# A change to a kernel

A Trainium2 kernel in Tile. Each change is traced through the code before it is run; then its result is given, and at the end why.

## The inputs

From the reference program:

~~~python
D_MODEL = 1024
BATCH = 1
SEQ = 1024
DEPTH = 1
ATT_HEADS = 8
ATT_KV_HEADS = 2
ATT_HEAD_DIM = 64
ATT_GROUP = ATT_HEADS // ATT_KV_HEADS
ATT_Q_DIM = ATT_HEADS * ATT_HEAD_DIM
ATT_KV_DIM = ATT_KV_HEADS * ATT_HEAD_DIM
WINDOW = 128
ATT_BLOCK = 128
ROPE_DIM = ATT_HEAD_DIM // 4
ROPE_THETA = 500000.0
GLA_HEADS = 4
GLA_KEY_DIM = D_MODEL // 2
GLA_VAL_DIM = D_MODEL
GLA_DK = GLA_KEY_DIM // GLA_HEADS
GLA_DV = GLA_VAL_DIM // GLA_HEADS
GLA_GATE_RANK = 16
GLA_GATE_NORM = 16.0
GLA_CHUNK = 64
N_EXPERTS = 16
EXPERT_FF = D_MODEL
CAPACITY_FACTOR = 2
PLE_DIM = 256
EPS = 1e-6
IN_SIZES = (ATT_Q_DIM, ATT_KV_DIM, ATT_KV_DIM,
            GLA_KEY_DIM, GLA_KEY_DIM, GLA_VAL_DIM, GLA_VAL_DIM,
            GLA_GATE_RANK, GLA_GATE_RANK, D_MODEL, D_MODEL)
IN_DIM = ATT_Q_DIM + 2 * ATT_KV_DIM + 2 * GLA_KEY_DIM + 2 * GLA_VAL_DIM + 2 * GLA_GATE_RANK + 2 * D_MODEL
kernel_name = "hybrid_swa_gla_ecmoe_block"
_drawn_inputs = setup_inputs
def setup_inputs(seed: int = 0) -> dict:
    key = jax.random.key(seed)
    ks = jax.random.split(key, 32)
    f32 = jnp.float32
    L, D = DEPTH, D_MODEL
    def w(k, shape, fan_in):
        return jax.random.normal(k, shape, f32) * (fan_in ** -0.5)
    def gain(k, shape):
        return 1.0 + 0.1 * jax.random.normal(k, shape, f32)
    x = jax.random.normal(ks[0], (BATCH, SEQ, D), f32)
    p = jax.random.normal(ks[1], (L, BATCH, SEQ, PLE_DIM), f32)
    offsets = jax.random.randint(ks[2], (BATCH, 1), 0, 1024, dtype=jnp.int32)
    positions = jnp.arange(SEQ, dtype=jnp.int32)[None, :] + offsets
    return {
        "x": x,
        "p": p,
        "positions": positions,
        "norm_mix": gain(ks[3], (L, D)),
        "w_in": w(ks[4], (L, D, IN_DIM), D),
        "gla_gate_up_fwd": w(ks[5], (L, GLA_GATE_RANK, GLA_KEY_DIM), GLA_GATE_RANK),
        "gla_gate_bias_fwd": 1.0 + 0.5 * jax.random.normal(ks[6], (L, GLA_KEY_DIM), f32),
        "gla_gate_up_bwd": w(ks[7], (L, GLA_GATE_RANK, GLA_KEY_DIM), GLA_GATE_RANK),
        "gla_gate_bias_bwd": 1.0 + 0.5 * jax.random.normal(ks[8], (L, GLA_KEY_DIM), f32),
        "attn_sink": 0.5 * jax.random.normal(ks[9], (L, ATT_HEADS), f32),
        "gla_norm": gain(ks[10], (L, GLA_VAL_DIM)),
        "w_branch_attn": w(ks[11], (L, ATT_Q_DIM, D), ATT_Q_DIM),
        "w_branch_gla": w(ks[12], (L, GLA_VAL_DIM, D), GLA_VAL_DIM),
        "w_out": w(ks[13], (L, D, D), D),
        "norm_ffn": gain(ks[14], (L, D)),
        "w_router": w(ks[15], (L, D, N_EXPERTS), D),
        "w_exp_gate": w(ks[16], (L, N_EXPERTS, D, EXPERT_FF), D),
        "w_exp_up": w(ks[17], (L, N_EXPERTS, D, EXPERT_FF), D),
        "w_exp_down": w(ks[18], (L, N_EXPERTS, EXPERT_FF, D), EXPERT_FF),
        "norm_ple": gain(ks[19], (L, D)),
        "w_ple_gate": w(ks[20], (L, D, D), D),
        "w_ple": w(ks[21], (L, PLE_DIM, D), PLE_DIM),
        "norm_final": gain(ks[22], (D,)),
    }
def setup_inputs(seed=0):
    import zlib
    import numpy as np
    out = dict(_drawn_inputs(seed))
    spreads = {}
    factors = {'attn_sink': 8.0, 'norm_ple': 3.221}
    for name, (base, spread) in spreads.items():
        noise = np.random.default_rng([zlib.crc32(name.encode()), seed]).standard_normal(out[name].shape)
        drawn = base * np.exp(spread * noise) if base else spread * noise
        out[name] = __import__('jax').numpy.asarray(drawn.astype(out[name].dtype))
    for name, factor in factors.items():
        out[name] = (out[name] * factor).astype(out[name].dtype)
    return out
~~~

## The kernel

This version passes the check below. Parts that the changes do not touch are left out, as marked.

~~~python
import math
from contextlib import ExitStack
import concourse.bass as bass
import concourse.tile as tile
from concourse import mybir
from concourse._compat import with_exitstack
F32 = mybir.dt.float32
F32R = mybir.dt.float32r
BF16 = mybir.dt.bfloat16
I32 = mybir.dt.int32
U8 = mybir.dt.uint8
AF = mybir.ActivationFunctionType
ALU = mybir.AluOpType
PSUM = bass.MemoryType.PSUM
DRAM = bass.MemoryType.DRAM
X = mybir.AxisListType.X
T = 1024
NT = 8
D = 1024
KC = 8
EPS = 1e-6
NE = 16
INV_FREQ = [float(500000.0 ** (-i / 8.0)) for i in range(8)]
C_QA, C_KA, C_QG, C_KG, C_VG, C_RG, C_Z, C_GA, C_GG = 0, 512, 768, 1280, 1792, 2816, 3840, 3872, 4896
# ... lines 25 to 31 left out
):
# ... lines 33 to 37 left out
    norm_ple, w_pg, w_ple = norm_ple[0], w_pg[0], w_ple[0]
    out = out[0]
    def pool(name, bufs=1, side=None, space=None):
        kw = {}
        if side:
            kw["side"] = side
        if space is not None:
            kw["space"] = space
        if space != DRAM:
            kw["reuse_waits"] = "tile"
        return tc.tile_pool(name=name, bufs=bufs, **kw)
    def dump(name, ap):
        if dbg is not None and name in dbg:
            nc.sync.dma_start(dbg[name], ap)
    const = ctx.enter_context(pool("const"))
    small = ctx.enter_context(pool("small", bufs=3))
    dram = ctx.enter_context(pool("dram", space=DRAM))
    ps = ctx.enter_context(pool("ps", bufs=2, space=PSUM))
    wraw = ctx.enter_context(pool("wraw", bufs=2))
    BUFS = {"mm": 2, "tr": 2, "a": 2, "b": 2}
    def bank(tag="mm"):
        return ps.tile([128, 512], F32, tag=tag, name="ps_" + tag, bufs=BUFS[tag])
    def bcast_row(ap1d, n):
        return bass.AP(tensor=ap1d.tensor, offset=ap1d.offset, ap=[[0, 128], [1, n]])
    def split(hi, lo, src, eng=nc.vector):
        return nc.scalar.copy(hi, src), eng.tensor_sub(lo, src, hi)
    def mm3(out_ps, sh, sl, mh, ml, start, stop):
        nc.tensor.matmul(out_ps, sh, mh, start=start, stop=False)
        nc.tensor.matmul(out_ps, sh, ml, start=False, stop=False)
        nc.tensor.matmul(out_ps, sl, mh, start=False, stop=stop)
    def rstd_of(ssum, n, n_col=1, sp=None):
        sp = sp or small
        eng = nc.vector
        shape = [128, n_col]
        v = sp.tile(shape, F32, name=f"rs_v{n_col}")
        eng.tensor_scalar(v, ssum, 1.0 / n, EPS, op0=ALU.mult, op1=ALU.add)
        y = sp.tile(shape, F32, name=f"rs_y{n_col}")
        t = sp.tile(shape, F32, name=f"rs_t{n_col}")
        eng.tensor_scalar(t.bitcast(I32), v.bitcast(I32), 1, None, op0=ALU.logical_shift_right)
        eng.tensor_scalar(y.bitcast(I32), t.bitcast(I32), -1.0, float(0x5F3759DF), op0=ALU.mult, op1=ALU.add)
        for c in (-3.0, -12.0, None):
# ... lines 79 to 83 left out
            if c is not None:
                eng.scalar_tensor_tensor(y, t, c, y, op0=ALU.add, op1=ALU.mult)
            else:
                eng.tensor_scalar(t, t, -0.5 / 4096, 1.5 / 16, op0=ALU.mult, op1=ALU.add)
                eng.tensor_mul(y, y, t)
        return y
    ident = const.tile([128, 128], F32, name="ident")
    nc.gpsimd.memset(ident, 1.0)
    nc.gpsimd.affine_select(ident, ident, pattern=[[1, 128]], compare_op=ALU.is_equal,
                            fill=0.0, base=0, channel_multiplier=-1)
    warm = const.tile([128, 1], F32, name="warm")
    nc.vector.memset(warm, 0.0)
    nc.scalar.activation(warm, warm, AF.Sin)
    sA = ExitStack()
    aT_pool = sA.enter_context(pool("aT", side="right"))
    aT_h = aT_pool.tile([128, KC, T], F32R, name="aT_h")
    aT_l = aT_pool.tile([128, KC, T], F32R, name="aT_l")
    sT = ExitStack()
    tmpc = sT.enter_context(pool("tmpc"))
    gst = tmpc.tile([32, 128], F32, name="gst")
    nc.scalar.dma_start(gst[0:8], gla_norm.rearrange("(c p) -> c p", p=128))
# ... lines 105 to 110 left out
    sinkb = const.tile([128, 8], F32, name="sinkb")
# ... lines 112 to 114 left out
    pt = bank("tr")
    nc.tensor.transpose(pt[:, 0:32], gst, ident[0:32, 0:32])
    nc.tensor.transpose(pt[:, 32:40], posf, ident[0:8, 0:8])
    cols = const.tile([128, 40], F32, name="cols")
    nc.vector.tensor_copy(cols, pt[:, 0:40])
    gnorm, nfcol, plcol, posc = cols[:, 0:8], cols[:, 16:24], cols[:, 24:32], cols[:, 32:40]
    cosT = const.tile([128, 8, 8], F32, name="cosT")
    sinT = const.tile([128, 8, 8], F32, name="sinT")
    jp = tmpc.tile([128, 128], I32, name="jp")
    nc.gpsimd.iota(jp, pattern=[[1, 128]], base=0, channel_multiplier=-1)
    bmask = const.tile([128, 128], U8, name="bmask")
    nc.vector.tensor_scalar(bmask, jp, 0.0, None, op0=ALU.is_lt)
    tri = const.tile([128, 128], BF16, name="tri")
    nc.vector.tensor_scalar(tri, jp, 0.0, None, op0=ALU.is_ge)
# ... lines 129 to 135 stand in the diff
    posT = const.tile([128, NT, NE], BF16, name="posT")
    sT.close()
    whl = ctx.enter_context(pool("whl", bufs=4))
    def piece(loads, kc=KC, n=256, hl=None, cuts=1, eng=nc.vector):
        raw = wraw.tile([128, kc, n], F32, tag="raw", name="raw")
        h, l = [(hl or whl).tile([128, kc, n], F32R, tag=x if hl else "hi", name=x) for x in ("wh", "wl")]
# ... lines 142 to 145 left out
        for i in range(cuts):
            ks = slice(i * kc // cuts, (i + 1) * kc // cuts)
            split(h[:, ks], l[:, ks], raw[:, ks], eng)
        return h, l
    def proj_tok(ps_ap, w, t, c0, n):
        tt = slice(t * 128, (t + 1) * 128)
        for k in range(KC):
            mm3(ps_ap, aT_h[:, k, tt], aT_l[:, k, tt], w[0][:, k, c0:c0 + n], w[1][:, k, c0:c0 + n],
                k == 0, k == KC - 1)
    def proj_T(ps_ap, w, half, c0, src=None, nk=KC):
        sh, sl = src or (aT_h, aT_l)
        tt = slice(half * 512, half * 512 + 512)
        for k in range(nk):
            mm3(ps_ap, w[0][:, k, c0:c0 + 128], w[1][:, k, c0:c0 + 128], sh[:, k, tt], sl[:, k, tt],
                k == 0, k == nk - 1)
    sZ = ExitStack()
    zp = sZ.enter_context(pool("zp"))
    em = zp.tile([128, 4, 2, 8], F32, name="em")
    sg_d = dram.tile([2, D, T], F32, name="sg_d")
    m1_d = dram.tile([D, T], F32, name="m1_d")
    oT_d = dram.tile([D, T], F32, name="oT_d")
    b_d = dram.tile([4, 4, 128, 512], F32, name="b_d")
    def gate_piece(g, q):
        base = (C_GA, C_GG)[g]
# ... lines 170 to 187 left out
    gp = sB.enter_context(pool("gp"))
    new_sg = lambda: gp.tile([128, 2, 512], F32, tag="sgr", name="sgr", bufs=2)
    kT_h = atA.tile([128, 2, T], F32R, name="kT_h", bufs=1)
    kT_l = atA.tile([128, T], F32R, name="kT_l", bufs=1)
    va = atA.tile([128, NT, 128], F32, name="va", bufs=1)
    identb = atA.tile([128, 128], BF16, name="identb", bufs=1)
    nc.vector.tensor_copy(identb, ident)
    amask = atA.tile([128, 2, 128], BF16, name="amask", bufs=1)
    nc.gpsimd.memset(amask, 0.0)
    nc.gpsimd.affine_select(amask[:, 0], amask[:, 0], pattern=[[1, 128]], compare_op=ALU.is_ge,
                            fill=-1e30, base=0, channel_multiplier=-1)
    nc.gpsimd.affine_select(amask[:, 1], amask[:, 1], pattern=[[-1, 128]], compare_op=ALU.is_ge,
                            fill=-1e30, base=0, channel_multiplier=1)
    nsink = atA.tile([128, 8], F32, name="nsink", bufs=1)
    nc.vector.tensor_scalar(nsink, sinkb, -1.0, None, op0=ALU.mult)
    def rope(dst, t, nh, pre):
        v = dst.rearrange("p (h d) -> p h d", d=64)
        t1, t2 = v[:, :, 0:8], v[:, :, 8:16]
        cs = cosT[:, t].unsqueeze(1).to_broadcast([128, nh, 8])
        sn = sinT[:, t].unsqueeze(1).to_broadcast([128, nh, 8])
# ... lines 208 to 213 left out
        nc.vector.tensor_add(t2, tm[2], tm[3])
    def kv_tile(t):
        pq = bank("mm")
        proj_tok(pq[:, 0:256], w_kv, t, 0, 256)
        nc.vector.tensor_copy(va[:, t], pq[:, 128:256])
# ... lines 219 to 224 stand in the diff
        for g in range(2):
            r, o = [slice(i * 64, i * 64 + 64) for i in (g, 1 - g)]
            nc.scalar.copy(kT_h[r, g, tt], pt[r, 0:128])
            nc.gpsimd.tensor_copy(kT_h[o, g, tt], kT_h[r, g, tt])
            nc.vector.tensor_sub(kT_l[r, tt], pt[r, 0:128], kT_h[r, g, tt])
    qts, qT, w_q = [], {}, []
    def q_proj(t):
        qt = qtp.tile([128, 512], F32, name="qt")
        pq = bank("b")
# ... lines 234 to 238 left out
        qts.append(qt)
    with pool("wqp") as wqp, pool("pro", bufs=2) as pro, pool("pro1") as pro1:
        nmix = gp.tile([128, D], F32, tag="sgr", name="nmix", bufs=2)
        ss = pro1.tile([128, NT], F32, name="ssx")
        xts = []
        def load_x(t):
            xt = pro.tile([128, D], F32, name="xt", bufs=4)
            nc.sync.dma_start(xt, x[t * 128:(t + 1) * 128])
            xts.append(xt)
        load_x(0)
        nc.sync.dma_start(nmix, bcast_row(norm_mix, D))
        w_kv = piece([(0, w_in[:, C_KA:C_KA + 256])], cuts=2, eng=nc.gpsimd)
        load_x(1)
        w_q.append(piece([(0, w_in[:, 0:256])], cuts=2))
        load_x(2)
        w_q.append(piece([(0, w_in[:, 256:512])], hl=wqp, cuts=2))
        load_x(3)
        rs = {}
        def norm_tile(t):
# ... lines 258 to 269 left out
            for g in range(2):
                pt = bank("tr")
                for c in range(4):
                    nc.tensor.transpose(pt[:, c * 128:(c + 1) * 128],
                                        a[:, (g * 4 + c) * 128:(g * 4 + c + 1) * 128], ident)
                sl = (slice(None), slice(g * 4, g * 4 + 4), slice(t * 128, (t + 1) * 128))
                split(aT_h[sl], aT_l[sl], pt.rearrange("p (c t) -> p c t", c=4))
        def rotary():
# ... lines 278 to 282 left out
            nc.vector.tensor_tensor(ang, posc.unsqueeze(2).to_broadcast([128, 8, 8]),
                                    invf.unsqueeze(1).to_broadcast([128, 8, 8]), op=ALU.mult)
            MAGIC = 12582912.0
            C1 = 6.28125
            C2 = float(int((2 * math.pi - C1) * 2 ** 20)) / 2 ** 20
            C3 = 2 * math.pi - C1 - C2
            nc.vector.tensor_scalar(nrd, ang, 1.0 / (2 * math.pi), MAGIC, op0=ALU.mult, op1=ALU.add)
            nc.vector.tensor_scalar(nrd, nrd, -MAGIC, None, op0=ALU.add)
            for c in (C1, C2, C3):
                nc.vector.scalar_tensor_tensor(ang, nrd, -c, ang, op0=ALU.mult, op1=ALU.add)
# ... lines 293 to 296 left out
            nc.vector.tensor_scalar(cosT, cosT, -2.0, 1.0, op0=ALU.mult, op1=ALU.add)
        norm_tile(0)
        norm_tile(1)
        rotary()
# ... lines 301 to 308 stand in the diff
    U = zu.tile([128, 2, 512], F32R, name="U")
    def z_proj():
        with pool("zw") as zw:
            wz = zw.tile([128, KC, 128], F32, name="wz")
# ... lines 313 to 316 left out
            wz_h = zw.tile([128, KC, 128], F32R, name="wz_h")
            wz_l = zw.tile([128, KC, 128], F32R, name="wz_l")
            split(wz_h, wz_l, wz)
            nc.gpsimd.memset(zT[96:128].bitcast(F32), 1.0)
            for half in range(2):
                pz = bank()
# ... lines 323 to 337 left out
            nc.gpsimd.iota(pidx, pattern=[[0, 1]], base=0, channel_multiplier=1)
# ... lines 339 to 348 left out
    with pool("lp") as lp:
        one = lp.tile([128, 128], F32, name="one")
        nc.gpsimd.memset(one, 1.0)
        for h in range(4):
# ... lines 353 to 366 left out
            for u in (3, 2, 1, 0):
                nc.vector.tensor_sub(lt[:, u], lm[:, u], lt[:, u])
                for c in range(4):
                    ls = slice(c * 128, c * 128 + 128)
# ... lines 371 to 383 left out
    def q_tile(t):
        pt = bank("tr")
# ... lines 386 to 388 left out
        pt = pt.rearrange("p (c t) -> p c t", c=4)
# ... lines 390 to 395 left out
    def attn_block(b):
# ... lines 397 to 406 left out
        for cp in range(2):
# ... lines 408 to 440 left out
            po = bank("b")[:, 0:256]
            for j in range(nk):
                pt = bank("tr")
# ... lines 444 to 455 left out
    def m1_half(half, q):
        wba_v = w_ba.rearrange("(g c d) n -> g d c n", g=2, d=64)
        hs = slice(half * 512, half * 512 + 512)
        raw = wraw.tile([128, 4, 512], F32, tag="raw", name="raw")
        for g in range(2):
            nc.sync.dma_start(raw[g * 64:(g + 1) * 64], wba_v[g][:, :, q * 512:(q + 1) * 512])
        wh, wl = [whl.tile([128, 4, 512], F32R, tag="hi", name=x) for x in ("wh", "wl")]
        split(wh, wl, raw)
        for c2 in range(2):
            sg = gp.tile([128, 2, 512], F32, tag="sgr", name="sgr", bufs=2)
            rows = slice(q * 512 + c2 * 256, q * 512 + c2 * 256 + 256)
# ... lines 467 to 486 left out
    g1 = sC.enter_context(pool("g1"))
    g2 = sC.enter_context(pool("g2"))
    gnh = g2.tile([128, 8], F32, name="gnh")
    nc.vector.tensor_scalar(gnh, gnorm, 0.5, None, op0=ALU.mult)
    def gla_head(h):
        hc = slice(h * 128, (h + 1) * 128)
        w_v = piece([(0, w_in[:, C_VG + h * 256:C_VG + (h + 1) * 256])])
        v_h = g2.tile([128, NT, 256], F32R, name="v_h")
        v_l = g1.tile([128, NT, 256], F32R, name="v_l")
        for u in range(4):
            pv = bank().rearrange("p (a n) -> p a n", a=2)
# ... lines 498 to 500 left out
            split(v_h[:, tt], v_l[:, tt], pv)
# ... lines 502 to 504 left out
        Q = {}
        def half_qk(half):
            qr = g1.tile([128, 512], F32, name="qr")
            kr = g1.tile([128, 512], F32, name="kr")
            pq = bank()
            proj_T(pq, w_qk, half, 0)
            nc.scalar.mul(qr, pq, 128.0 ** -0.5)
            pk = bank()
            proj_T(pk, w_qk, half, 128)
            nc.scalar.copy(kr, pk)
            return qr, kr
        def quarter(u, qr, kr):
# ... lines 517 to 524 stand in the diff
            cs = slice(2 * u, 2 * u + 2)
            epc = ep.rearrange("p d (c l) -> p d c l", l=128)
            nc.vector.tensor_copy(egm[:, 0, cs], epc[:, 0, :, 127])
            nc.vector.tensor_copy(egm[:, 1, cs], epc[:, 1, :, 0])
            nc.vector.tensor_tensor(ep, ep, qr[:, ls].unsqueeze(1).to_broadcast([128, 2, 256]), op=ALU.mult)
            nc.vector.tensor_tensor(en, en, kr[:, ls].unsqueeze(1).to_broadcast([128, 2, 256]), op=ALU.mult)
            qf = (g2.tile([128, 256], F32R, name="qf_h", bufs=4), g2.tile([128, 256], F32R, name="qf_l", bufs=4))
# ... lines 532 to 539 stand in the diff
                                    en.rearrange("p d l -> p (d l)")[:, i * 128:(i + 1) * 128], ident)
            ktk = (g1.tile([128, 2, 2, 128], F32R, name="ktk_h", bufs=2),
# ... lines 542 to 548 stand in the diff
            w = g2.tile([128, 256], F32, name="st", bufs=2)
            if prev is None:
                nc.vector.tensor_copy(w, kv)
            else:
                nc.vector.scalar_tensor_tensor(w, prev[0], prev[1], kv, op0=ALU.mult, op1=ALU.add)
            sh = g2.tile([128, 256], F32R, name="sh", bufs=2)
            sl = g2.tile([128, 256], F32R, name="sl", bufs=2)
            nc.scalar.mul(sh, w, f)
            nc.vector.scalar_tensor_tensor(sl, w, f, sh.bitcast(F32), op0=ALU.mult, op1=ALU.subtract)
            return (w, f), (sh, sl)
        st, sp = None, None
        hq = {}
        def ensure(u):
            if u in Q:
                return
# ... lines 564 to 577 stand in the diff
                nc.vector.copy_predicated(am[:, j], bmask, pa[:, 1, j])
# ... lines 579 to 591 stand in the diff
                    ensure((n - 1) // 2)
                    f = small.tile([128, 1], F32, name="fb")
                    nc.vector.tensor_mul(f, egm[:, 1, n:n + 1], em[:, h, 1, n - 1:n])
                    st, sp = state(st, f, pk[:, 1])
# ... lines 596 to 601 stand in the diff
        st, sp = None, None
        for n in range(1, 8):
            f = small.tile([128, 1], F32, name="ff")
            nc.vector.tensor_mul(f, egm[:, 0, n - 1:n], em[:, h, 0, n:n + 1])
            st, sp = state(st, f, kvf[:, n - 1])
            po = bank("b")
            qf = Q[n // 2][0]
            ls = slice((n % 2) * 128, (n % 2) * 128 + 128)
            mm3(po[:, 0:256], qf[0][:, ls], qf[1][:, ls], sp[0], sp[1], True, True)
            nc.vector.tensor_add(oa[:, n], po[:, 0:256], oa[:, n])
        rT = g2.tile([128, 2, T], F32, name="rT")
        for c in range(2):
            for half in range(2):
                pr = bank()
# ... lines 616 to 618 left out
                nc.vector.scalar_tensor_tensor(rT[:, c, half * 512:half * 512 + 512], th, 1.0, pr,
                                               op0=ALU.add, op1=ALU.mult)
        dst = rT if h < 3 else wraw.tile([128, 2, T], F32, tag="raw", name="raw")
        ss = small.tile([128, NT], F32, name="ss8")
# ... lines 623 to 628 left out
        for c in range(2):
            for half in range(2):
                pt = bank("tr")
                for i in range(4):
                    nc.tensor.transpose(pt[:, i * 128:(i + 1) * 128],
                                        oa[:, half * 4 + i, c * 128:(c + 1) * 128], ident)
                hs = slice(half * 512, half * 512 + 512)
                nc.vector.scalar_tensor_tensor(dst[:, c, hs], pt, gnh[:, 2 * h + c:2 * h + c + 1], rT[:, c, hs],
                                               op0=ALU.mult, op1=ALU.mult)
        if h < 3:
            nc.gpsimd.dma_start(oT_d[h * 256:(h + 1) * 256].rearrange("(c p) t -> p c t", p=128), rT)
        return dst, w_g
    for h in range(4):
        oT_last, w_g = gla_head(h)
    sC.close()
# ... lines 644 to 650 stand in the diff
        hi, lo = [slot(p, shape, F32R) for p in pools]
        nc.scalar.copy(hi, raw)
        if eng is None:
            nc.vector.tensor_sub(lo[:, 0:2], raw[:, 0:2], hi[:, 0:2])
            nc.gpsimd.tensor_sub(lo[:, 2:4], raw[:, 2:4], hi[:, 2:4])
        else:
            eng.tensor_sub(lo, raw, hi)
        return hi, lo
    last_load = [None]
    def loaded(p, shape, ap, queue=nc.sync):
        raw = slot(p, shape)
        last_load[0] = queue.dma_start(raw, ap.rearrange("(c p) n -> p c n", p=128)).ins
        return raw
    def mpiece(w, k0, c0, rawp, pools, eng=nc.vector, gain=None, queue=nc.sync):
        raw = loaded(rawp, (4, 512), w[k0 * 128:(k0 + 4) * 128, c0:c0 + 512], queue)
        if gain is None:
            return parts(raw, (4, 512), pools, eng)
        hi, lo = [slot(p, (4, 512), F32R) for p in pools]
        for k in range(4):
            g = gain[:, k0 + k:k0 + k + 1]
# ... lines 671 to 685 stand in the diff
    rawC = ctx.enter_context(pool("rawC", bufs=4, side="right"))
    sM = ExitStack()
    mg = sM.enter_context(pool("mg", bufs=2, side="right"))
    mT = [slot(rawC, (KC, 256)) for _ in range(4)]
    for q in range(4):
        if q + 1 < 4:
            bg.append(parts(bg_load(q + 1, wraw if q == 0 else rawX), (KC, 256), LL))
        wh, wl = bg[q]
        rows = slice(q * 256, q * 256 + 256)
        sg2, m12, pms = [], [], {}
        for half in range(2):
# ... lines 697 to 699 left out
            with tc.issue_after(after_oT):
                nc.sync.dma_start(sg, sg_d[1, rows, hs].rearrange("(c p) t -> p c t", p=128))
                nc.sync.dma_start(m1, m1_d[rows, hs].rearrange("(c p) t -> p c t", p=128))
            sg2.append(sg)
            m12.append(m1)
        groups = [(half, c) for half in range(2) for c in range(2)]
        if q == 0:
            order = [(k, g) for k in range(KC) for g in groups]
        else:
            order = [(k, (half, c)) for half in range(2) for k in range(KC) for c in range(2)]
        for k, (half, c) in order:
            if k == 0:
                pms[half, c] = bank("b" if half else "mm")
            hs = slice(half * 512, half * 512 + 512)
            cs = slice(c * 128, c * 128 + 128)
            mm3(pms[half, c], wh[:, k, cs], wl[:, k, cs], oT[k // 2][0][:, k % 2, hs], oT[k // 2][1][:, k % 2, hs],
                k == 0, k == KC - 1)
            if k == KC - 1:
                sg = sg2[half][:, c]
                nc.vector.scalar_tensor_tensor(sg, sg, 1.0, pms[half, c], op0=ALU.add, op1=ALU.mult)
                for i in range(2):
                    ts = slice(i * 256, i * 256 + 256)
                    nc.vector.tensor_add(mT[2 * half + i][:, 2 * q + c], sg[:, ts], m12[half][:, c, ts])
    wo = {(0, 0): mpiece(w_out, 0, 0, wraw, LL)}
    for k, c, pl in ((1, 0, AA), (0, 1, AA), (1, 1, LL)):
        wo[k, c] = mpiece(w_out, 4 * k, 512 * c, wraw if c else rawX, pl)
    sM.close()
# ... lines 727 to 733 stand in the diff
    o2 = sO.enter_context(pool("o2", bufs=2, side="right"))
    nffn = o2.tile([128, D], F32, name="nffn", bufs=1)
    nc.sync.dma_start(nffn, bcast_row(norm_ffn, D))
    wr = o1.tile([128, KC, 32], F32, name="wr")
    nc.vector.memset(wr, 0.0)
    nc.sync.dma_start(wr[:, :, 0:NE], w_router.rearrange("(c p) e -> p c e", p=128))
    affA = o1.tile([128, NT, NE], F32, name="affA")
    for k in range(KC):
        nc.vector.tensor_scalar(wr[:, k], wr[:, k], nfcol[:, k:k + 1], None, op0=ALU.mult)
    grp = {0: (0, 2), 2: (2, 4), 4: (4, 6), 6: (6, 7), 7: (7, 8)}
    cand = {g: o1.tile([NE, (b - a) * 128], F32, name=f"cand{g}") for g, (a, b) in grp.items()}
    place = {t: cand[g][:, (t - a) * 128:(t - a + 1) * 128] for g, (a, b) in grp.items() for t in range(a, b)}
    top = [o1.tile([NE, 128], F32, name=f"top{i}") for i in range(2)]
    srt = o1.tile([NE, 128], F32, name="srt")
    hs2 = o1.tile([NE, 128], F32, name="hs2")
# ... lines 749 to 766 left out
            cur = 1 - cur
            s //= 2
        return cur
    def sorted2(dst, src):
        a, b = src[:, 0:64], src[:, 64:128][:, ::-1]
# ... lines 772 to 783 stand in the diff
        return raw
    def p_turned(raw, pT):
        for g in range(2):
            pt = bank("tr")
            for c in range(4):
                nc.tensor.transpose(pt[:, c * 128:(c + 1) * 128],
                                    raw[:, 2 * g + c // 2, c % 2 * 128:c % 2 * 128 + 128], ident)
            sl = slice(2 * g, 2 * g + 2)
            split(pT[:, 0, sl], pT[:, 1, sl], pt.rearrange("p (t c k) -> p t c k", t=2, c=2))
    def p_product(pw, pT, wp, i):
        for c in range(2):
            cc = slice(c * 512, c * 512 + 512)
            po = bank("b")
            for k in range(2):
                mm3(po, pT[:, 0, i, k], pT[:, 1, i, k], wp[0][:, k, cc], wp[1][:, k, cc], k == 0, k == 1)
            nc.scalar.mul(pw[:, i % 2, cc], po, 0.5)
    for t in range(NT):
# ... lines 801 to 809 stand in the diff
                w = wo[k // 4, c]
                mm3(po, mh[:, k], ml[:, k], w[0][:, k % 4], w[1][:, k % 4], k == 0, k == KC - 1)
            cc = slice(c * 512, c * 512 + 512)
            nc.vector.scalar_tensor_tensor(ht[:, cc], po, 0.5, ht[:, cc], op0=ALU.mult, op1=ALU.add)
        nc.gpsimd.dma_start(h_d[tt], ht)
        xa = o2.tile([128, TW], F32, name="xa", bufs=1)
        ss = small.tile([128, 1], F32, name="ss")
        junk = o2.tile([128, D], BF16, name="junk", bufs=1)
        sq = nc.scalar.activation(junk, ht, AF.Square, accum_out=ss).ins
        rs = rstd_of(ss, D)
        hT = o2.tile([128, KC, 128], F32, name="hT", bufs=1)
        for g in range(2):
            pt = bank("tr")
            for c in range(4):
                nc.tensor.transpose(pt[:, c * 128:(c + 1) * 128],
                                    ht[:, (g * 4 + c) * 128:(g * 4 + c + 1) * 128], ident)
            nc.scalar.copy(hT[:, g * 4:g * 4 + 4], pt.rearrange("p (c t) -> p c t", c=4))
        pl = bank("a")
        for k in range(KC):
# ... lines 829 to 832 left out
        pa = bank("a")
        nc.tensor.transpose(pa[:, 0:128], lg4, ident)
        lg = small.tile([128, NE], F32, name="lg")
        nc.vector.tensor_reduce(lg, pa[:, 0:128].rearrange("p (g e) -> p e g", g=4)[:, 0:NE], axis=X, op=ALU.add)
        nmx = small.tile([128, 1], F32, name="nmx1")
# ... lines 838 to 840 left out
        den = small.tile([128, 1], F32, name="den1")
        nc.scalar.activation(aff, lg, AF.Exp, bias=nmx, scale=rs, accum_out=den)
        rd = small.tile([128, 1], F32, name="rd1")
        nc.vector.reciprocal(rd, den)
        nc.vector.tensor_scalar(aff, aff, rd, None, op0=ALU.mult)
        pa = bank("a")
        nc.tensor.transpose(pa[0:NE, 0:128], aff, ident)
        placed = nc.scalar.copy(place[t], pa[0:NE, 0:128]).ins
        nc.gpsimd.tensor_mul(xa[:, 0:D], ht, nffn)
        nc.gpsimd.tensor_copy(xa[:, D:D + NE], aff)
# ... lines 851 to 859 stand in the diff
                p_turned(p_raw, pT)
        if t == 2:
            top128(cand[0], top[0], 256)
        elif t in (4, 6):
            top128(cand[t - 2], srt, 256)
            merge(srt)
    for t in (6, 7):
        for i in range(2):
            top128(cand[t][:, i * 64:i * 64 + 64], hs2[:, i * 64:i * 64 + 64], 64)
        sorted2(srt, hs2)
        if t == 6:
# ... lines 871 to 888 stand in the diff
    tb = thr[:, 0:1].to_broadcast([128, NT, NE])
    nc.vector.tensor_tensor(msk[:, 0], affA, tb, op=ALU.is_gt)
    nc.vector.tensor_tensor(msk[:, 1], affA, tb, op=ALU.is_equal)
    pr = bank("a")
    prv = pr[:, 0:256].rearrange("p (a t e) -> p a t e", a=2, t=NT)
    nc.tensor.matmul(pr[:, 0:256], tri, msk.rearrange("p a t e -> p (a t e)"), start=True, stop=False)
    for t in range(NT - 1):
        n = NT - 1 - t
        for a in range(2):
            nc.tensor.matmul(prv[:, a, t + 1:NT], ones, msk[:, a, t:t + 1].to_broadcast([128, n, NE]),
                             start=False, stop=t == NT - 2 and a == 1)
    pr = pr[:, 0:256].rearrange("p (a t e) -> p a t e", a=2, t=NT)
    sl0 = o1.tile([128, NT, NE], F32, name="sl0")
    sl1 = o1.tile([128, NT, NE], F32, name="sl1")
# ... lines 903 to 910 stand in the diff
        nc.vector.tensor_tensor(oh, posT[:, :, e:e + 1].to_broadcast([128, NT, 128]),
                                iot.unsqueeze(1).to_broadcast([128, NT, 128]), op=ALU.is_equal)
# ... lines 913 to 922 stand in the diff
        xg = st[e]["xg"] = eg.tile([128, TW], F32, name="xg", bufs=1)
        return nc.gpsimd.indirect_dma_start(
            out=xg, out_offset=None, in_=xn_d[:, :],
            in_offset=bass.IndirectOffsetOnAxis(ap=st[e]["idx"][:, 0:1], axis=0)).ins
    for e in range(2):
# ... lines 928 to 953 stand in the diff
            nc.tensor.transpose(pt[:, c * 128:(c + 1) * 128],
                                src[:, (g * 4 + c) * 128:(g * 4 + c + 1) * 128], ident)
        split(th[:, g * 4:g * 4 + 4], tl[:, g * 4:g * 4 + 4], pt.rearrange("p (c t) -> p c t", c=4))
    def part(po, src, w, k2, c):
        n = n_pieces[0]
        eng = nc.gpsimd if n < 3 else None if n % 6 == 3 else nc.vector
        with ExitStack() as es:
            if n < 5:
                for ins in (found, placed):
                    es.enter_context(tc.issue_after(ins))
            if 6 <= n < 10:
                es.enter_context(tc.issue_after(gathered))
            wh, wl = mpiece(w, 4 * k2, 512 * c, next_pool(), next_parts(), eng, queue=nc.gpsimd if 6 <= n < 10 else nc.sync)
        for k in range(4):
            kk = 4 * k2 + k
            mm3(po, src[0][:, kk], src[1][:, kk], wh[:, k], wl[:, k], kk == 0, kk == KC - 1)
    def hl_pair(po, name, **kw):
        return [po.tile([128, KC, 128], F32R, name=name + x, **kw) for x in ("_h", "_l")]
    def begin(e, after=None):
        st[e]["xt"] = hl_pair(e2, "xt")
        col = st[e]["col"] = eg.tile([128, NE + 1], F32, name="col", bufs=NE)
        with tc.issue_after(after) if after else ExitStack():
            nc.scalar.copy(col, st[e]["xg"][:, D:TW])
        for g in range(2):
            transposed(st[e]["xg"], *st[e]["xt"], g)
    begin(0)
    for e in range(NE):
        s = st[e]
        hid = e2.tile([128, D], F32, tag="hid", name="hid", bufs=2)
        hT = hl_pair(e2, "hT")
        for c in range(2):
            cc = slice(c * 512, c * 512 + 512)
            pg = bank("mm")
            for k2 in range(2):
                part(pg, s["xt"], w_eg[e], k2, c)
            silu = nc.scalar.activation(hid[:, cc], pg, AF.Silu, scale=s["col"][:, NE:NE + 1])
            pu = bank("mm")
            for k2 in range(2):
                part(pu, s["xt"], w_eu[e], k2, c)
            nc.vector.scalar_tensor_tensor(hid[:, cc], pu, s["col"][:, NE:NE + 1], hid[:, cc], op0=ALU.mult, op1=ALU.mult)
            transposed(hid, *hT, c)
        pd = [bank("b"), bank("b")]
        for c in range(2):
            part(pd[c], hT, w_ed[e], 0, c)
            if c == 0 and e + 1 < NE:
                begin(e + 1, silu.ins)
        if e + 2 < NE:
            gather(e + 2)
        if e + 3 < NE:
            tokens(e + 3)
        y = e2.tile([128, D], F32, tag="hid", name="y", bufs=2)
        for c in range(2):
            part(pd[c], hT, w_ed[e], 1, c)
            nc.scalar.mul(y[:, c * 512:c * 512 + 512], pd[c], s["col"][:, e:e + 1])
        nc.gpsimd.indirect_dma_start(out=h_d[:, :], in_=y, in_offset=None, compute_op=ALU.add,
                                     out_offset=bass.IndirectOffsetOnAxis(ap=s["idx"][:, 0:1], axis=0))
# ... lines 1010 to 1020 stand in the diff
        p_product(pw, pT, wp, i)
        pws[4 + i] = pw[:, i % 2]
    sE.close()
    f2 = ctx.enter_context(pool("f2", bufs=2, side="right"))
    hs_ = {}
    def rows(src, t, n=2):
        r = next_pool().tile([128, 2, D], F32, tag="raw", name="raw")
        return r, nc.sync.dma_start(r[:, 0:n], src[t * 128:(t + n) * 128].rearrange("(c p) n -> p c n", p=128)).ins
    def keep(d, t, n, r):
        d.update({t + i: r[:, i] for i in range(n)})
    r, first = rows(h_d, 0, 1)
    keep(hs_, 0, 1, r)
# ... lines 1033 to 1045 stand in the diff
        nT = hl_pair(f2, "nT")
        for g in range(2):
            transposed(ht, *nT, g)
        junk = f2.tile([128, D], BF16, name="junk", bufs=1)
        ss = small.tile([128, 1], F32, name="ssf")
        nc.scalar.activation(junk, ht, AF.Square, accum_out=ss)
        rs = rstd_of(ss, D)
        rh = small.tile([128, 1], F32, name="rsh", bufs=4)
        nc.vector.tensor_scalar(rh, rs, 0.5, None, op0=ALU.mult)
        F[t] = ht, nT, rh
    def ple(t):
        tt = slice(t * 128, (t + 1) * 128)
        ht, nT, rh = F[t]
        pw = pws[t]
        last = t == NT - 1
        groups = [(0, 512), (512, 256), (768, 256)] if last else [(0, 512), (512, 512)]
        ss = small.tile([128, 3], F32, name="ss3")
        for i, (c0, n) in enumerate(groups):
            po = bank("mm")
            for k in range(KC):
                w = wg[k // 4, c0 // 512]
                ws = slice(c0 % 512, c0 % 512 + n)
                mm3(po[:, 0:n], nT[0][:, k], nT[1][:, k], w[0][:, k % 4, ws], w[1][:, k % 4, ws], k == 0, k == KC - 1)
            cc = slice(c0, c0 + n)
            sg = f2.tile([128, 512], F32, name="sg3")[:, 0:n]
            nc.scalar.activation(sg, po[:, 0:n], AF.Tanh, scale=rh)
            nc.vector.scalar_tensor_tensor(sg, sg, 1.0, pw[:, cc], op0=ALU.add, op1=ALU.mult)
            nc.vector.tensor_add(ht[:, cc], ht[:, cc], sg)
            nc.scalar.activation(sg, ht[:, cc], AF.Square, accum_out=ss[:, i:i + 1])
        sm = small.tile([128, 1], F32, name="ssm")
        nc.vector.tensor_reduce(sm, ss[:, 0:len(groups)], axis=X, op=ALU.add)
# ... lines 1077 to 1092 left out
def kernel(**inputs):
# ... lines 1094 to 1100 left out
    for name in _INS:
        a = _np.ascontiguousarray(inputs[name])
        arrays[f"in_{name}_dram"] = a
        args.append(nc.dram_tensor(f"in_{name}_dram", a.shape, _mybir.dt.from_np(a.dtype), kind="ExternalInput").ap())
    for i, (shape, dtype) in enumerate(_OUTS):
        dt = _mybir.dt.from_np(_np.dtype(dtype))
        args.append(nc.dram_tensor(f"out_{i}_dram", shape, dt, kind="ExternalOutput").ap())
# ... lines 1108 to 1112 left out
~~~

## The check

Each version is built for the chip and then run in the instruction-level simulator with its race detector on. The run must end, and the outputs must be finite and agree with the reference within bounds. A version can fail by a data race, a semaphore race, a deadlock, NaN or inf, wrong values, a read of memory that it has not written, or a refusal by the build. The simulator fills memory that was never written with NaN and refuses most reads of bytes that still belong to an earlier tile. Tile gives a tile its slot at its first write; tiles of one tag take their slots in the order in which the code first writes them, while other ready work may be reordered; a deadlock over slots is found when the kernel is built.

## Change 1, to the kernel above

~~~diff
--- before.py
+++ after.py
@@ -129,7 +129,7 @@
     ones = const.tile([128, 128], BF16, name="ones")
     nc.gpsimd.memset(ones, 1.0)
     iot = const.tile([128, 128], BF16, name="iot")
-    nc.gpsimd.iota(iot, pattern=[[1, 128]], base=0, channel_multiplier=0, allow_small_or_imprecise_dtypes=True)
+    nc.gpsimd.iota(iot, pattern=[[1, 128]], base=1, channel_multiplier=0, allow_small_or_imprecise_dtypes=True)
     tok = const.tile([128, NT, 2], BF16, name="tok")
     nc.gpsimd.iota(tok[:, :, 0], pattern=[[128, NT]], base=0, channel_multiplier=0, allow_small_or_imprecise_dtypes=True)
     nc.gpsimd.iota(tok[:, :, 1], pattern=[[0, NT]], base=0, channel_multiplier=1, allow_small_or_imprecise_dtypes=True)
@@ -219,6 +219,8 @@
         kt = atA.tile([128, 128], F32, name="kt", bufs=1)
         nc.scalar.copy(kt, pq[:, 0:128])
         rope(kt, t, 2, "rk")
+        return kt
+    def k_turned(t, kt):
         pt = bank("a")
         tt = slice(t * 128, (t + 1) * 128)
         nc.tensor.transpose(pt[:, 0:128], kt, ident)
@@ -301,8 +303,9 @@
         for t in range(NT):
             if 1 < t + 1 < NT:
                 norm_tile(t + 1)
-            kv_tile(t)
+            kt = kv_tile(t)
             q_proj(t)
+            k_turned(t, kt)
     sU = ExitStack()
     zu = sU.enter_context(pool("zu"))
     zT = zu.tile([128, T], F32R, name="zT")
@@ -517,8 +520,8 @@
             ls = slice((u % 2) * 256, (u % 2) * 256 + 256)
             b = g1.tile([128, 512], F32, name="b", bufs=2)
             nc.sync.dma_start(b, b_d[h, u])
-            ep = g1.tile([128, 2, 256], F32, name="ep")
-            en = g1.tile([128, 2, 256], F32, name="en")
+            ep = g1.tile([128, 2, 256], F32, name="ep", bufs=2)
+            en = g1.tile([128, 2, 256], F32, name="en", bufs=2)
             bd = b.rearrange("p (d l) -> p d l", d=2)
             nc.scalar.activation(ep, bd, AF.Exp, scale=1.0 / 16)
             nc.scalar.activation(en, bd, AF.Exp, scale=-1.0 / 16)
@@ -532,8 +535,6 @@
             qb = (g1.tile([128, 256], F32R, name="qb_h", bufs=2), g1.tile([128, 256], F32R, name="qb_l", bufs=2))
             split(qf[0], qf[1], ep[:, 0])
             split(qb[0], qb[1], ep[:, 1])
-            kk = (g1.tile([128, 2, 256], F32R, name="kk_h"), g1.tile([128, 2, 256], F32R, name="kk_l"))
-            split(kk[0], kk[1], en)
             pt = bank("tr")
             for i in range(4):
                 nc.tensor.transpose(pt[:, i * 128:(i + 1) * 128],
@@ -542,7 +543,7 @@
                    g1.tile([128, 2, 2, 128], F32R, name="ktk_l", bufs=2))
             pt4 = pt.rearrange("p (d c l) -> p d c l", d=2, c=2)
             split(ktk[0], ktk[1], pt4)
-            Q[u] = (qf, qb, kk, ktk)
+            Q[u] = (qf, qb, ep, en, ktk)
         kvf = g2.tile([128, 7, 256], F32, name="kvf")
         oa = g2.tile([128, NT, 256], F32, name="oa")
         def state(prev, f, kv):
@@ -564,14 +565,15 @@
             if u // 2 not in hq:
                 hq[u // 2] = half_qk(u // 2)
             quarter(u, *hq[u // 2])
-        for u in (3, 2, 1, 0):
+        AM = {}
+        def intra(u):
             ensure(u)
-            qf, qb, kk, ktk = Q[u]
+            _, _, ep, en, _ = Q[u]
             pa = bank("a").rearrange("p (d c l) -> p d c l", d=2, c=2)
-            for d, qq in ((0, qf), (1, qb)):
+            for d in range(2):
                 for j in range(2):
                     ls = slice(j * 128, j * 128 + 128)
-                    mm3(pa[:, d, j], kk[0][:, d, ls], kk[1][:, d, ls], qq[0][:, ls], qq[1][:, ls], True, True)
+                    nc.tensor.matmul(pa[:, d, j], en[:, d, ls], ep[:, d, ls], start=True, stop=True)
             am = g2.tile([128, 2, 128], F32, name="am")
             nc.scalar.copy(am, pa[:, 0])
             for j in range(2):
@@ -579,13 +581,16 @@
             amh = g1.tile([128, 2, 128], F32R, name="amh")
             aml = g1.tile([128, 2, 128], F32R, name="aml")
             split(amh, aml, am)
+            AM[u] = amh, aml
+        intra(3)
+        for u in (3, 2, 1, 0):
+            qf, qb, _, _, ktk = Q[u]
+            amh, aml = AM[u]
             po = bank("b").rearrange("p (a n) -> p a n", a=2)
             for j in (1, 0):
                 n = 2 * u + j
                 ls = slice(j * 128, j * 128 + 128)
-                mm3(po[:, j], amh[:, j], aml[:, j], v_h[:, n], v_l[:, n], True, sp is None)
-                if sp is not None:
-                    mm3(po[:, j], qb[0][:, ls], qb[1][:, ls], sp[0], sp[1], False, True)
+                old = sp
                 pk = bank("a").rearrange("p (d n) -> p d n", d=2)
                 if n > 0:
                     mm3(pk[:, 1], ktk[0][:, 1, j], ktk[1][:, 1, j], v_h[:, n], v_l[:, n], True, True)
@@ -596,6 +601,11 @@
                 if n < 7:
                     mm3(pk[:, 0], ktk[0][:, 0, j], ktk[1][:, 0, j], v_h[:, n], v_l[:, n], True, True)
                     nc.scalar.copy(kvf[:, n], pk[:, 0])
+                if j == 0 and u:
+                    intra(u - 1)
+                mm3(po[:, j], amh[:, j], aml[:, j], v_h[:, n], v_l[:, n], True, old is None)
+                if old is not None:
+                    mm3(po[:, j], qb[0][:, ls], qb[1][:, ls], old[0], old[1], False, True)
             nc.scalar.copy(oa[:, 2 * u:2 * u + 2], po)
         w_r = piece([(0, w_in[:, C_RG + h * 256:C_RG + (h + 1) * 256])])
         w_g = gate_piece(1, 3) if h == 3 else None
@@ -644,7 +654,8 @@
     sZ.close()
     rawX = ctx.enter_context(pool("rawX", bufs=2))
     rawA = ctx.enter_context(pool("rawA", bufs=4))
-    rawB = ctx.enter_context(pool("rawB", bufs=4))
+    rawB = ctx.enter_context(pool("rawB", bufs=2))
+    rawE = ctx.enter_context(pool("rawE", bufs=2))
     def slot(p, shape, dt=F32):
         return p.tile([128, *shape], dt, tag="hi" if p is whl else "raw", name="slot")
     def parts(raw, shape, pools, eng=nc.vector):
@@ -671,15 +682,15 @@
             nc.scalar.mul(hi[:, k], raw[:, k], g)
             nc.vector.scalar_tensor_tensor(lo[:, k], raw[:, k], g, hi[:, k].bitcast(F32), op0=ALU.mult, op1=ALU.subtract)
         return hi, lo
-    LL, AA, BB = (whl, whl), (rawA, rawA), (rawB, rawB)
+    LL, AA = (whl, whl), (rawA, rawA)
     def bg_load(q, p):
         return loaded(p, (KC, 256), w_bg[:, q * 256:(q + 1) * 256])
     bg = [parts(bg_load(0, rawX), (KC, 256), LL)]
     oT = []
     for h, rp in enumerate((rawX, wraw, rawX)):
-        oT.append(parts(loaded(rp, (2, T), oT_d[h * 256:(h + 1) * 256]), (2, T), AA if h < 2 else BB))
+        oT.append(parts(loaded(rp, (2, T), oT_d[h * 256:(h + 1) * 256]), (2, T), AA if h < 2 else (rawB, rawB)))
     after_oT = last_load[0]
-    oT.append(parts(oT_last, (2, T), BB))
+    oT.append(parts(oT_last, (2, T), (rawE, rawE)))
     with pool("sgp", bufs=2, side="right") as sgp:
         gate_proj(1, 3, lambda: [sgp.tile([128, 512], F32, name="sgh") for _ in range(2)], w_g)
     sA.close()
@@ -727,7 +738,6 @@
     TW = D + NE + 1
     h_d = dram.tile([T, D], F32, name="h_d")
     xn_d = dram.tile([T, TW], F32, name="xn_d")
-    pw_d = dram.tile([512, D], F32, name="pw_d")
     so1 = ExitStack()
     o1 = so1.enter_context(pool("o1", side="right"))
     sO = ExitStack()
@@ -772,12 +782,10 @@
         nc.vector.tensor_tensor(dst[:, 0:64], a, b, op=ALU.max)
         nc.vector.tensor_tensor(dst[:, 64:128], a, b, op=ALU.min)
         assert ordered([dst, src], 32) == 0
-    def msplit(i):
-        hi, lo = [slot(rawB, (KC, 256), F32R) for _ in range(2)]
-        for a in range(2):
-            sl = (slice(None), slice(None), slice(a * 128, a * 128 + 128))
-            split(hi[sl], lo[sl], mT[i][sl], nc.vector if i == a == 0 else nc.gpsimd)
-        return hi, lo
+    def msplit(t):
+        hl = slot(rawB, (2, KC, 128), F32R)
+        split(hl[:, 0], hl[:, 1], mT[t // 2][:, :, t % 2 * 128:t % 2 * 128 + 128], nc.gpsimd if t else nc.vector)
+        return hl
     def p_load(pool_, t0):
         raw = slot(pool_, (2, 4, 256))[:, 0]
         nc.sync.dma_start(raw, p[t0 * 128:(t0 + 4) * 128].rearrange("(c p) n -> p c n", p=128))
@@ -801,9 +809,11 @@
         tt = slice(t * 128, (t + 1) * 128)
         ht = o2.tile([128, D], F32, name="ht")
         nc.sync.dma_start(ht, x[tt])
-        if t % 2 == 0:
-            mm_ = msplit(t // 2)
-        mh, ml = [m[:, :, (t % 2) * 128:(t % 2) * 128 + 128] for m in mm_]
+        if t == 0:
+            hl = {0: msplit(0)}
+        if t + 1 < NT:
+            hl[t + 1] = msplit(t + 1)
+        mh, ml = hl[t][:, 0], hl[t][:, 1]
         for c in range(2):
             po = bank("mm")
             for k in range(KC):
@@ -851,9 +861,9 @@
         nc.gpsimd.tensor_copy(xa[:, D + NE:TW], rs)
         nc.gpsimd.dma_start(xn_d[tt], xa)
         if t == 2:
-            p_raw = p_load(wraw, 0)
+            p_raw = p_load(rawX, 0)
             with tc.issue_after(sq):
-                wp = parts(loaded(wraw, (2, D), w_ple), (2, D), (rawC, rawC), nc.gpsimd)
+                wp = parts(loaded(rawX, (2, D), w_ple), (2, D), (rawC, rawC), nc.gpsimd)
         if t == 5:
             pT = slot(rawC, (2, 4, 2, 128), F32R)
             with tc.issue_after(sq):
@@ -871,18 +881,15 @@
             merge(srt)
     sO.close()
     eg = ctx.enter_context(pool("eg", bufs=2))
-    tg = o1.tile([NE, 2, 128], F32, name="tg")
     gtl = o1.tile([NE, 2, 128], F32, name="gtl")
     cg = o1.tile([NE, 2], F32, name="cg")
     larger(gtl[:, 0], top[0], srt)
     nc.vector.tensor_reduce(cg[:, 0:1], gtl[:, 0], axis=X, op=ALU.min)
     nc.vector.tensor_scalar(gtl[:, 1], gtl[:, 0], cg[:, 0:1], None, op0=ALU.is_gt)
     nc.vector.tensor_reduce(cg[:, 1:2], gtl[:, 1], axis=X, op=ALU.add)
-    nc.vector.tensor_copy(tg[:, 0], cg[:, 0:1].to_broadcast([NE, 128]))
-    nc.vector.tensor_copy(tg[:, 1], cg[:, 1:2].to_broadcast([NE, 128]))
     pt = bank("a")
     for i in range(2):
-        nc.tensor.transpose(pt[:, i * NE:(i + 1) * NE], tg[:, i], ident[0:NE, 0:NE])
+        nc.tensor.transpose(pt[:, i * NE:(i + 1) * NE], cg[:, i:i + 1].to_broadcast([NE, 128]), ident[0:NE, 0:NE])
     thr = o1.tile([128, 2, NE], F32, name="thr")
     nc.vector.tensor_copy(thr, pt[:, 0:2 * NE].rearrange("p (i e) -> p i e", i=2))
     msk = o1.tile([128, 2, NT, NE], BF16, name="msk")
@@ -903,8 +910,7 @@
     nc.vector.tensor_tensor(sl0, pr[:, 0], msk[:, 0], op=ALU.mult)
     nc.vector.tensor_tensor(sl1, pr[:, 1], thr[:, 1:2].to_broadcast([128, NT, NE]), op=ALU.add)
     nc.vector.tensor_tensor(sl1, sl1, msk[:, 1], op=ALU.mult)
-    nc.vector.tensor_tensor(sl0, sl0, sl1, op=ALU.add)
-    nc.vector.tensor_scalar(posT, sl0, -1.0, None, op0=ALU.add)
+    nc.vector.tensor_tensor(posT, sl0, sl1, op=ALU.add)
     st = {}
     def tokens(e):
         oh = eg.tile([128, NT, 128], BF16, name="oh", bufs=1)
@@ -913,10 +919,8 @@
         pi = bank("a")
         for t in range(NT):
             nc.tensor.matmul(pi[:, 0:2], oh[:, t], tok[:, t], start=t == 0, stop=t == NT - 1)
-        idxf = small.tile([128, 2], F32, name="idxf")
-        nc.vector.tensor_copy(idxf, pi[:, 0:2])
         idx = eg.tile([128, 1], I32, name="idx", bufs=NE)
-        ins = nc.vector.tensor_tensor(idx, idxf[:, 0:1], idxf[:, 1:2], op=ALU.add).ins
+        ins = nc.vector.tensor_scalar(idx, pi[:, 0:1], pi[:, 1:2], None, op0=ALU.add).ins
         st[e] = dict(idx=idx)
         return ins
     def gather(e):
@@ -928,26 +932,25 @@
         found = tokens(e)
         gathered = gather(e)
     tokens(2)
+    pws = {}
     for i in range(4):
         if i % 2 == 0:
             pw = slot(rawX, (2, D))
         p_product(pw, pT, wp, i)
-        if i % 2:
-            nc.scalar.dma_start(pw_d[(i - 1) * 128:(i + 1) * 128].rearrange("(c p) n -> p c n", p=128), pw)
+        pws[i] = pw[:, i % 2]
     so1.close()
     sE = ExitStack()
     e2 = sE.enter_context(pool("e2", side="right"))
     rawD = ctx.enter_context(pool("rawD"))
-    cycle = [wraw] * 2 + [rawB] * 4 + [rawC] * 4 + [rawD]
-    pairs = [LL, LL, AA, AA, (rawX, rawX)]
-    first_pairs = pairs[:4] * 2
+    cycle = [wraw] * 2 + [rawE] * 2 + [rawB] * 2 + [rawC] * 4 + [rawD]
+    pairs = [LL, LL, AA, AA]
     n_pieces = [0]
     def next_pool():
         n_pieces[0] += 1
         return cycle[(n_pieces[0] - 1) % len(cycle)]
     def next_parts():
         n = n_pieces[0] - 1
-        return first_pairs[n] if n < len(first_pairs) else pairs[(n + 1) % len(pairs)]
+        return pairs[n % len(pairs)]
     def transposed(src, th, tl, g):
         pt = bank("tr")
         for c in range(4):
@@ -1010,11 +1013,10 @@
     def next_slot(shape, dt=F32):
         return slot(next_pool(), shape, dt)
     p_raw = p_load(next_pool(), 4)
-    wp = parts(loaded(next_pool(), (2, D), w_ple), (2, D), next_parts())
+    wp = parts(loaded(next_pool(), (2, D), w_ple), (2, D), (next_pool(), next_pool()))
     pT = next_slot((2, 4, 2, 128), F32R)
     p_turned(p_raw, pT)
     wg = {(k, 0): mpiece(w_pg, 4 * k, 0, next_pool(), next_parts(), gain=plcol) for k in range(2)}
-    pws = {}
     for i in range(4):
         if i % 2 == 0:
             pw = next_slot((2, D))
@@ -1033,13 +1035,10 @@
     with tc.issue_after(first):
         wg.update({(k, 1): mpiece(w_pg, 4 * k, 512, next_pool(), next_parts(), gain=plcol) for k in range(2)})
         keep(hs_, 1, 2, rows(h_d, 1)[0])
-        keep(pws, 0, 2, rows(pw_d, 0)[0])
         nfin = next_pool().tile([128, 2, D], F32, tag="raw", name="raw")[:, 0]
         nc.sync.dma_start(nfin, bcast_row(norm_final, D))
         for t in (2, 4, 6):
             keep(hs_, t + 1, 2 if t < 6 else 1, rows(h_d, t + 1, 2 if t < 6 else 1)[0])
-            if t == 2:
-                keep(pws, t, 2, rows(pw_d, t)[0])
     F = {}
     def front(t):
         ht = hs_[t]
~~~

### Trace

1. The diff in order.
- `iot` starts at 1.
- `kv_tile` returns `kt`; the turn moves to `k_turned`, after `q_proj`.
- `ep`, `en` get 2 slots in g1; `kk_h`, `kk_l` go; `Q[u]` carries `ep, en`.
- `intra(u)` computes `am`, `amh`, `aml` with single F32 matmuls in a tag "a" bank, called one u ahead; the `po` products move after the state update.
- `rawB` shrinks to 2 slots, `rawE` (2) is new; `oT[2]` sits in rawB, `oT[3]` in rawE.
- `pw_d` goes; `pws[0..3]` stay in rawX slots.
- `msplit(t)` makes one 8 KiB tile per t in rawB.
- `p_raw` and the raw `w_ple` load use rawX.
- `tg` goes; the transposes read a broadcast of `cg`.
- `posT` loses its -1; `idx` comes from one `tensor_scalar` on PSUM.
- `cycle` has 2+2+2+4+1 = 11 entries; `pairs = [LL, LL, AA, AA]`, indexed by `n % 4`.
- The second `wp` takes `(next_pool(), next_pool())`; the `pw_d` reloads go.

2. Does the slot numbering still match? `tri` is inclusive (`is_ge`), so ranks start at 1. Selected tokens carry 1..128, unselected ones 0. `iot` is now 1..128, all exact in BF16, so 0 matches nothing. The shift is consistent.

3. `k_turned`: `kt` has bufs=1. The order is kv_tile(t), q_proj(t), k_turned(t), kv_tile(t+1), so the next `kt` is written after the last reader in code order. `tt` is defined inside `k_turned`. Sound.

4. GLA. The calls run: intra(3) makes quarter 3; u=3, n=6 calls ensure(2); intra(2) follows; u=2, n=4 calls ensure(1). Quarter 1 takes the ep/en slots of quarter 3, read last by intra(3). `qb` and `ktk` (bufs=2) of quarter 3 were also last read in trip u=3. The g1 total is unchanged: kk gives back 2 x 2 KiB, ep and en add 2 x 2 KiB.

5. `amh` has one slot in g1, and `if j == 0 and u: intra(u - 1)` precedes `mm3(po[:, j], amh[:, j], ...)` for j=0. Does that lock? The new `amh` waits for that mm3. The mm3 needs the old `amh`, `v_h`, `qb` and `old`, none of which depends on the new `amh`; `sh`, `sl` have 2 slots, so `old` survives the state update. The mm3 is ready work and can be scheduled ahead of the copy. No cycle comes from these lines, only a delay.

6. PSUM in this part: each `pa` quarter is one start-and-stop matmul; a later start clears bits, not data. `po[:, 1]` is complete before `po[:, 0]` starts. F32 operands in SBUF and an F32 bank raise no objection.

7. `msplit`: hl[t+1] takes the slot of hl[t-1], whose matmuls are already written in the code. `wp` at t=2 takes the rawC slots of mT[0] and mT[1]; mT[1] is last read by msplit(3), emitted earlier in the same trip. `pT` at t=5 takes mT[2], last read by msplit(5) at t=4. These close.

8. rawX after t=2: p_raw, raw wp, then pw for i=0 and pw for i=2. p_raw is last read at t=5. `cycle` and `pairs` no longer name rawX, so `pws[0..3]` survive to the end.

9. `idx`: in0 is a PSUM tensor and `pi[:, 1:2]` a pointer scalar; the Trainium skill's PSUM page says VectorE takes at most one tensor input from PSUM and that pointer scalars do not count. Legal. The `cg` transposes read [16,128] with step 0; `msk` is already broadcast into a matmul, there as the moving operand, and both `cg` columns are written before.

10. Now the piece counter. Each expert calls `part` 8 times for gate and up and 4 times for down: 12, so 192 in all, indices 0..191. With pairs by n % 4, LL and AA each serve two pieces out of four; whl and rawA have 4 slots, so each holds exactly two live pairs. In the expert loop each pair is freed by its own piece's mm3, so this runs.

11. After the loop, by index: p_raw 192; raw wp 193; wp hi and lo 194, 195; pT 196; wg(0,0) 197; wg(1,0) 198; pw 199 and 200; rows(h_d, 0, 1) 201; wg(0,1) 202; wg(1,1) 203. The pools for 193..196 are cycle entries 6..9, the four rawC slots, without conflict.

12. Which pairs do the four wg pieces get? 197 % 4 = 1, LL. 198 % 4 = 2, AA. 202 % 4 = 2, AA. 203 % 4 = 3, AA. Three pairs fall on rawA, needing 6 slots of 4. Check of the count against the old code: wp had no extra calls, so wg fell on 195, 196, 200, 201; (n+1) % 5 gives 1, 2, 1, 2, that is LL, AA, LL, AA, which fits. The two new `next_pool()` calls and the new period break that balance.

13. Can the third pair wait its turn? wg(1,1) must take the slots of wg(1,0). `ple(t)` reads `wg[k // 4, c0 // 512]` with k up to 7, so wg(1,0) is read in the first group of every t, last at t=7. The second group of `ple(0)` reads wg(1,1). Its `po` is a "mm" bank with 2 slots, first written in code order, and the second group of `ple(1)` needs wg(1,1) as well, so both banks are held before `ple(2)` can take one: `ple(7)` waits for `ple(0)` group 1, which waits for wg(1,1), which waits for `ple(7)`. The wait is circular on every schedule.

14. Weighing: steps 2 to 9 found no fault, with the one-slot `amh` the closest call. The rawA shortage follows from printed numbers and does not depend on timing. The forecast is that the build finds a slot deadlock among the final wg weights.

Verdict before the run: it deadlocks (chance of passing: 4 in 100).

### Result

The version deadlocked.

~~~text
DeadlockException: Deadlock detected!
Tile slot_14484 (needed by I-14486, InstActivation from kernel.py::682) is waiting for a slot of tag 'raw' of pool 'rawA' (bufs=4); all of that tag's slots are held by slot_14388, slot_14389, slot_14472, slot_14473.
Tile nT_h_14572 (needed by I-14579, InstTensorCopy from kernel.py::63) is waiting for a slot of tag 'nT_h' (without tag= or offset=, a tile's tag is its name) of pool 'f2' (bufs=2); all of that tag's slots are held by nT_h_14504, nT_h_14538.
Tile ps_tr_14688 (needed by I-14689, InstMatmult from kernel.py::957) is waiting for a slot of tag 'tr' of pool 'ps' (bufs=2); all of that tag's slots are held by ps_tr_14574, ps_tr_14581.
Tile ps_mm_14751 (needed by I-14752, InstMatmult from kernel.py::65) is waiting for a slot of tag 'mm' of pool 'ps' (bufs=2); all of that tag's slots are held by ps_mm_14637, ps_mm_14721.
Tile ssf_15045 (needed by I-15046, InstActivation from kernel.py::1050) is waiting for a slot of tag 'ssf' (without tag= or offset=, a tile's tag is its name) of pool 'small' (bufs=3); all of that tag's slots are held by ssf_14703, ssf_14817, ssf_14931.
If the tiles on a line above must be live at the same time, raise bufs= for their tag or give some of them another tag.
  line 1107, in kernel: with _tile.TileContext(nc) as tc:
~~~

## Trying a fix

Steps 12 and 13 found it: in rawA, slot_14388 and slot_14389 fit wg(1,0), slot_14472 and slot_14473 fit wg(0,1), and slot_14484, written at line 682, is the first part of wg(1,1). The other lines of the message follow from that wait.

~~~diff
--- before.py
+++ after.py
@@ -1017,5 +1017,5 @@
     pT = next_slot((2, 4, 2, 128), F32R)
     p_turned(p_raw, pT)
-    wg = {(k, 0): mpiece(w_pg, 4 * k, 0, next_pool(), next_parts(), gain=plcol) for k in range(2)}
+    wg = {(k, 0): mpiece(w_pg, 4 * k, 0, next_pool(), (LL, AA)[k], gain=plcol) for k in range(2)}
     for i in range(4):
         if i % 2 == 0:
@@ -1034,5 +1034,5 @@
     keep(hs_, 0, 1, r)
     with tc.issue_after(first):
-        wg.update({(k, 1): mpiece(w_pg, 4 * k, 512, next_pool(), next_parts(), gain=plcol) for k in range(2)})
+        wg.update({(k, 1): mpiece(w_pg, 4 * k, 512, next_pool(), (LL, AA)[k], gain=plcol) for k in range(2)})
         keep(hs_, 1, 2, rows(h_d, 1)[0])
         nfin = next_pool().tile([128, 2, D], F32, tag="raw", name="raw")[:, 0]
~~~

The four weight pieces now place four tiles in whl and four in rawA, exactly their slots, after the expert pairs are released. The raw-tile rotation is unchanged; its last tiles 204 to 208 reuse four rawC slots and rawD after their readers. No space is added. The remaining risk is a value error or race in the change that the build refusal hid, or a use in the left-out tail; the count itself looks closed. Chance of passing: 90 in 100.

The patched version passed the check.

The run confirms that the build completes and the outputs agree once the pairs are named; the patched version was not run on a chip. The patch cures the fault and gives up no part of the change. Only the second edit alters the choice: 197 and 198 already gave LL and AA. Giving `next_parts` a counter of its own is another place to mend, not run. That the message's other lines follow from the `rawA` wait leans on the omitted calls of `ple`.

## Why change 1 failed

The rule, from the message and the check's account of Tile: a tile's first write waits until a slot of its tag is free, so tiles that must live together may not outnumber the slots. Before the change, the pair index `(n + 1) % 5` gave the four final pieces, at indices 195, 196, 200 and 201, the pairs LL, AA, LL, AA: four tiles in each four-slot pool.

On a chip. The build stops while the instructions are being ordered, so no program exists and nothing reaches a chip.

The trace in hindsight. Steps 11 to 13 decided it, with indices 197, 198, 202, 203 and three pairs on `rawA`. Step 12 names the new calls and the new period: the calls give these indices, and with the new period these give the three pairs on `rawA`. The new index `n % 4` at the old indices would also overfill a pool: 195, 196, 200, 201 modulo 4 give 3, 0, 0, 1, three pairs on LL (not run). Step 13 says that wg(1,1) must take the slots of wg(1,0); any free slot of `rawA` would do, and wg(0,1) holds the other two. The wait stays circular, because the second group of every `ple(t)` reads wg(0,1). Step 13's claim that the reads go on to t=7 leans on the omitted lines that call `front` and `ple`; the queue in the message agrees. The patched version leaves every other line of the change in place, `pws[0..3]` in their `rawX` slots included, so its pass settles the doubts of steps 2 to 9 for this check.

To carry over. When a change alters the length of a rotating list of pools, or adds calls to the counter that indexes it, recompute the indices of the tiles that stay live together and count the slots per pool, because the rotation that suited short-lived pieces may put too many long-lived ones in one pool.
